# A change to a kernel

A Trainium2 kernel in Tile. Each change is traced through the code before it is run; then its result is given, and at the end why.

## The inputs

From the reference program:

~~~python
D_MODEL = 1024
BATCH = 1
SEQ = 256
DEPTH = 2
N_EVEN = (DEPTH + 1) // 2
N_ODD = DEPTH // 2
A_QK_DIM = 64
A_V_DIM = 2 * A_QK_DIM
A_WIDTH = D_MODEL // 2
A_HEADS = A_WIDTH // A_V_DIM
ROPE_DIM = A_QK_DIM // 4
ROPE_THETA = 500000.0
Q_BLOCK = 128
B_WIDTH = D_MODEL // 2
B_HEADS = 8
B_HEAD_DIM = B_WIDTH // B_HEADS
CONV_WIDTH = 4
LRU_C = 8.0
IN_WIDTH = 3 * A_WIDTH + 2 * B_WIDTH
POOL_WINDOWS = (2, 4, 8, 16)
POOL_GROUPS = len(POOL_WINDOWS)
POOL_GROUP_DIM = D_MODEL // POOL_GROUPS
FFN_DIM = 2816
N_EXPERTS = 8
TOP_K = 2
EXPERT_DIM = 3584
NORM_EPS = 1e-6
SUBLN_EPS = 1e-5
kernel_name = "hybrid_diffattn_rglru_pool_moe"
~~~

The reference program's inputs, by name, type and shape:

~~~text
x: float32 [1, 256, 1024]
ln_mix_even: float32 [1, 1024]
w_in_even: float32 [1, 1024, 2560]
lam_q1: float32 [1, 64]
lam_k1: float32 [1, 64]
lam_q2: float32 [1, 64]
lam_k2: float32 [1, 64]
subln_g: float32 [1, 128]
conv_w: float32 [1, 4, 512]
conv_b: float32 [1, 512]
rg_wa: float32 [1, 8, 64, 64]
rg_ba: float32 [1, 8, 64]
rg_wx: float32 [1, 8, 64, 64]
rg_bx: float32 [1, 8, 64]
rg_lam: float32 [1, 512]
w_out_even: float32 [1, 1024, 1024]
ln_ffn_even: float32 [1, 1024]
ffn_wg: float32 [1, 1024, 2816]
ffn_wu: float32 [1, 1024, 2816]
ffn_wd: float32 [1, 2816, 1024]
ln_mix_odd: float32 [1, 1024]
pool_w: float32 [1, 4, 256, 256]
pool_scale: float32 [1, 1024]
ln_ffn_odd: float32 [1, 1024]
router_w: float32 [1, 1024, 8]
moe_wg: float32 [1, 8, 1024, 3584]
moe_wu: float32 [1, 8, 1024, 3584]
moe_wd: float32 [1, 8, 3584, 1024]
final_g: float32 [1024]
~~~

## The kernel

This version passes the check below. Parts that the changes do not touch are left out, as marked.

~~~python
import math
from contextlib import ExitStack
import numpy as np
import concourse.bass as bass
import concourse.tile as tile
from concourse import mybir
from concourse._compat import with_exitstack
F32 = mybir.dt.float32
F32R = mybir.dt.float32r
BF16 = mybir.dt.bfloat16
I32 = mybir.dt.int32
U32 = mybir.dt.uint32
AF = mybir.ActivationFunctionType
OP = mybir.AluOpType
AX = mybir.AxisListType
P = 128
S = 256
D = 1024
KD = D // P
NT = S // P
W = 2048
H = 4
FFN = 2816
FC = FFN // 256
E = 8
ED = 3584
EC = ED // 256
WINDOWS = (2, 4, 8, 16)
# ... lines 29 to 34 stand in the diff
LAM_INIT = 0.8 - 0.6 * math.exp(-0.3 * 0)
C_MASK, C_TRI, C_ONE, C_IOTA, C_ROPE, C_BAND = 0, 128, 256, 384, 512, 576
NB = 3 * 4 * P
C_END = C_BAND + NB
Q_LNE, Q_LNF, Q_LNO, Q_LNR, Q_SUB, Q_CW, Q_CB, Q_BA, Q_BX, Q_LAM = 0, 8, 16, 24, 32, 33, 49, 53, 57, 61
Q_ID = 65
Q_END = Q_ID + P
R_FG, R_PS, R_LQ = 0, D, 2 * D
R_END = 2 * D + 256
@with_exitstack
def hybrid_kernel(ctx, tc, x, cst, prm, row, gate, rtr, w_in, w_out, w_gu, w_dn, w_pool, m_gu, m_dn, out):
    nc = tc.nc
    act, dve, pool, pe, sp = nc.scalar, nc.vector, nc.gpsimd, nc.tensor, nc.sync
    ctx.enter_context(tc.manual_schedule())
    keep = ctx.enter_context(tc.tile_pool(name="keep", bufs=1))
    raws = ctx.enter_context(tc.tile_pool(name="raws", bufs=RA))
    halves = ctx.enter_context(tc.tile_pool(name="halves", bufs=HB))
    ps = ctx.enter_context(tc.tile_pool(name="ps", bufs=1, space=bass.MemoryType.PSUM))
    def bank(tag, name):
        return ps.tile([P, 512], F32, tag=tag, name=name, bufs={"acc": 4, "gu": 3, "tp": 1}[tag])
    h = keep.tile([P, NT, D], F32, name="h")
    cs = keep.tile([P, C_BAND], F32, name="cs")
    pr = keep.tile([P, Q_END], F32, name="pr")
    act.dma_start(pr, prm)
    sp.dma_start(h[:, :, 0:512], x.rearrange("(t p) d -> p t d", p=P)[:, :, 0:512])
    ident = pr[:, Q_ID:Q_ID + P]
    junk = keep.tile([P, D // 2], BF16, name="junk")
    warm = keep.tile([P, 2], F32, name="warm")
    pool.memset(warm, 0.0)
    dve.memset(junk, 0.0)
    act.activation(warm, warm, AF.Copy)
    def keep_warm(n, src):
        b = bank("gu", "warm")
        for _ in range(n):
            pe.matmul(b[:, 0:src.shape[-1]], src[:, 0:P], src, start=True, stop=True)
    keep_warm(WARM[2], junk)
    order = [("in", w_in[i]) for i in range(10)]
    order += [("out", w_out[i]) for i in range(4)]
    for c in range(FC + 1):
        if c < FC:
            order += [("gu", w_gu[2 * c]), ("gu", w_gu[2 * c + 1])]
        if c > 0:
            order += [("dn", w_dn[c - 1])]
    order += [("pool", w_pool[0])]
    for n in range(E * EC + 1):
        if n < E * EC:
            order += [("mgu", m_gu[2 * n]), ("mgu", m_gu[2 * n + 1])]
# ... lines 82 to 103 stand in the diff
                s_ = slice(a * W // cut, (a + 1) * W // cut)
# ... lines 105 to 120 stand in the diff
    def run_quarters(parts, splits, jobs, eng):
        for q, mms in enumerate(parts):
            for job in jobs.get(q, ()):
                job()
            for piece, a in splits.get(q, ()):
                split_half(piece, a, eng)
            for job in jobs.get(q + 0.5, ()):
                job()
            for dst, l, r, start, stop in mms:
                l, r = (v_() if callable(v_) else v_ for v_ in (l, r))
                pe.matmul(dst, l, r, start=start, stop=stop)
    def run_piece(products, jobs=None, when=(0, 2), eng=None):
        i = at["piece"]
        at["piece"] += 1
# ... lines 135 to 148 stand in the diff
        if scale is None:
            act.activation(dh, src, AF.Copy)
            dve.tensor_sub(dl, src, dh.bitcast(F32))
        else:
            act.activation(dh, src, AF.Copy, scale=scale)
            dve.scalar_tensor_tensor(dl, src, scale, dh.bitcast(F32), op0=OP.mult, op1=OP.subtract)
    nwt = keep.tile([P, 2, 8], F32, name="nwt")
    def rstd_steps(dst, v_):
        t_ = nwt[:, 1, 0:v_.shape[-1]]
        return [lambda: dve.tensor_scalar(dst.bitcast(I32), v_.bitcast(I32), -0.5, float(0x5F1FFFF9), op0=OP.mult, op1=OP.add),
                lambda: dve.scalar_tensor_tensor(t_, dst, -0.703952253, dst, op0=OP.mult, op1=OP.mult),
                lambda: dve.tensor_mul(t_, t_, v_),
                lambda: dve.scalar_tensor_tensor(dst, t_, 0.703952253 * 2.38924456, dst, op0=OP.add, op1=OP.mult),
# ... lines 162 to 165 left out
    ssq = keep.tile([P, NT, 2], F32, name="ssq")
    rs = keep.tile([P, NT], F32, name="rs")
    idb = keep.tile([P, P], BF16, name="idb")
    def squares(j, ts=range(NT), src=h):
        for t in ts:
            act.activation(junk, src[:, t, j * 512:(j + 1) * 512], AF.Square, scale=1.0 / 32, accum_out=ssq[:, t, j:j + 1])
    def rs_steps():
        v_ = nwt[:, 0, 0:NT]
        return [lambda: dve.scalar_tensor_tensor(v_, ssq[:, :, 0], 1e-6, ssq[:, :, 1], op0=OP.add, op1=OP.add)] + rstd_steps(rs, v_)
# ... lines 175 to 177 left out
    def new_xt(name):
        return [keep.tile([P, KD, S], F32R, tag="x" + p, name=name + p, bufs=2) for p in "hl"]
    def transpose_pair(kk):
        b = bank("gu", f"xt{kk}").rearrange("p (k s) -> p k s", k=2)
        for k2 in range(2):
            for t in range(NT):
                k = 2 * kk + k2
                pe.transpose(b[:, k2, t * P:(t + 1) * P], h[:, t, k * P:(k + 1) * P], ident)
        return b
    def halve_pair(kk, b, dst, gain, between=None):
        ks = [(2 * kk + k2, b[:, k2, :]) for k2 in range(2)]
        for k, src in ks:
            act.activation(dst[0][:, k, :], src, AF.Copy, scale=gain[:, k:k + 1])
        for k, src in ks:
            dve.scalar_tensor_tensor(dst[1][:, k, :], src, gain[:, k:k + 1], dst[0][:, k, :].bitcast(F32),
                                     op0=OP.mult, op1=OP.subtract)
            for step in (between or ())[:3]:
# ... lines 195 to 201 stand in the diff
            dve.tensor_scalar(rows_["dg"][:, t, :], ident, rs[:, t:t + 1], None, op0=OP.mult)
    def rs_row_b():
        b = bank("tp", "rsr")
        for t in range(NT):
            pe.matmul(b[:, t * P:(t + 1) * P], cs[:, C_ONE:C_ONE + P], rows_["dg"][:, t, :], start=True, stop=True)
        act.activation(rsr, b[:, 0:S], AF.Copy)
    load_to(2)
    rows_ = {}
    with tc.tile_pool(name="mix", bufs=1) as mx:
        load_to(3)
        lq = mx.tile([P, 256], F32, name="lq")
        sp.dma_start(lq, row[:, R_LQ:R_END].to_broadcast([P, 256]))
        load_to(4)
        sp.dma_start(cs, cst[:, 0:C_BAND])
        gw = mx.tile([P, 4, 2, P], F32, name="gw")
        sp.dma_start(gw, gate)
        load_to(RA)
# ... lines 219 to 221 left out
        bs = [transpose_pair(kk) for kk in range(2)]
        for kk in range(2):
            halve_pair(kk, bs[kk], xt, lne)
        split_half(0, 0)
        def rest_of_x():
            bs = [transpose_pair(kk) for kk in range(2, 4)]
            split_half(0, 1, dve)
            squares(0)
            for kk in range(2):
                halve_pair(kk + 2, bs[kk], xt, lne)
            split_half(1, 0)
            squares(1)
            split_half(1, 1)
# ... lines 235 to 237 left out
        xb = mx.tile([P, 4, S + 4], F32, name="xb")
# ... lines 239 to 250 left out
        def prepare_more():
            act.activation(z, z, AF.Exp, scale=-1.0)
# ... lines 253 to 268 left out
        def prepare_c():
            pool.tensor_tensor(lv[:, 4:5], lv[:, 3:4], lv[:, 2:3], op=OP.subtract)
            pool.tensor_scalar(nlam, lv[:, 4:5], -LAM_INIT, None, op0=OP.add)
            pool.tensor_scalar(gs8, pr[:, Q_SUB:Q_SUB + 1], 1.0 - LAM_INIT, None, op0=OP.mult)
            pool.tensor_copy(idb, ident)
# ... lines 274 to 278 left out
        def channels(b):
            return P, lambda w: [(b[:, c, :], w(KD * c + k)[u], xt[t_][:, k, :], k == 0 and i == 0, k == KD - 1 and i == 2)
                                 for c in range(2) for i, (u, t_) in enumerate(PARTS) for k in range(KD)]
        def first_channels(bs):
            return P, lambda w: [(bs[c][:, 0:S], w(2 * k + c)[u], xt[t_][:, k, :], k == 0 and i == 0, k == KD - 1 and i == 2)
                                 for k4 in range(2) for i, (u, t_) in enumerate(PARTS) for c in range(2)
                                 for k in range(4 * k4, 4 * k4 + 4)]
        def tokens(bs, a):
            return 512, lambda w: [(bs[t], xt[t_][:, 4 * a + k, t * P:(t + 1) * P], w(k)[u], 4 * a + k == 0 and i == 0,
                                    4 * a + k == KD - 1 and i == 2)
                                   for k in range(4) for i, (u, t_) in enumerate(PARTS) for t in range(NT)]
        def ch_bank(nm):
            return bank("acc", nm).rearrange("p (c s) -> p c s", c=2)
        cv = mx.tile([P, 4, S], F32, name="cv")
        qk = mx.tile([P, NT, 2, 512], F32, name="qk")
        v = mx.tile([P, NT, 512], F32, name="v")
        qkT = [mx.tile([P, H, S], F32, name=f"{n}T") for n in "qk"]
        def xb_out(ch, b):
            dve.tensor_tensor(xb[:, ch, 4:], b, rsr, op=OP.mult)
        def conv(ch):
            act.activation(cv[:, ch, :], xb[:, ch, 4:], AF.Identity, bias=pr[:, Q_CB + ch:Q_CB + ch + 1],
                           scale=pr[:, Q_CW + 12 + ch:Q_CW + 13 + ch])
            for j in range(3):
                i = Q_CW + j * 4 + ch
                dve.scalar_tensor_tensor(cv[:, ch, :], xb[:, ch, 1 + j:1 + j + S], pr[:, i:i + 1], cv[:, ch, :],
                                         op0=OP.mult, op1=OP.add)
        ri = mx.tile([P, 2, 4, S], F32, name="ri")
        gbank = {}
        def gates_a(g, cc):
            b = gbank[g, cc] = bank("gu", f"g{g}{cc}").rearrange("p (c s) -> p c s", c=2)
# ... lines 309 to 316 left out
        la = mx.tile([P, 4, S], F32, name="la")
        th = mx.tile([P, 4, S], F32, name="th")
        a2, rec = ri[:, 0], th
        fl = "p c s -> p (c s)"
        def lru_a():
            for ch in range(4):
                act.activation(la[:, ch, :], ri[:, 0, ch, :], AF.Exp, scale=nsp[:, ch:ch + 1])
                act.activation(th[:, ch, :], ri[:, 0, ch, :], AF.Tanh, scale=psp[:, ch:ch + 1])
# ... lines 325 to 334 left out
        def qk_out(bs, a, t):
            act.activation(qk[:, t, a, :], bs[t], AF.Copy, scale=rs[:, t:t + 1])
        def v_out(bs, t):
            act.activation(v[:, t, :], bs[t], AF.Copy, scale=rs[:, t:t + 1])
        def rope(t, a):
# ... lines 340 to 342 left out
            co = cs[:, r0:r0 + 16].rearrange("p (o c) -> p o c", o=1).to_broadcast([P, 8, 16])
            dve.tensor_tensor(r_[:, 0], q8, co, op=OP.mult)
            for half in range(2):
                sn = cs[:, r0 + 16 + 8 * half:r0 + 24 + 8 * half].rearrange("p (o c) -> p o c", o=1).to_broadcast([P, 8, 8])
# ... lines 347 to 349 left out
        def qkT_a(a, hp):
            b = qb[a, hp] = bank("gu", f"qkT{a}{hp}").rearrange("p (h s) -> p h s", h=2)
            for h2 in range(2):
                for t in range(NT):
                    hd = 2 * hp + h2
                    pe.transpose(b[:, h2, t * P:(t + 1) * P], qk[:, t, a, hd * P:(hd + 1) * P], ident)
# ... lines 356 to 362 left out
        def scores_a(g):
            t, h0, hs = GROUPS[g]
            nk = (t + 1) * P
            bb = sb[g] = [bank("gu" if g == 1 else "acc", f"sc{t}{h0}{m}") for m in range(2)]
# ... lines 367 to 372 left out
        def scores_b(g):
            t, h0, hs = GROUPS[g]
            for m in range(2):
                gs = slice(4 * m + h0, 4 * m + h0 + hs)
                dve.tensor_reduce(mxs[:, t, gs], sb[g][m].rearrange("p (h s) -> p h s", h=hs), axis=AX.X, op=OP.max)
            for m in range(2):
                gs = slice(4 * m + h0, 4 * m + h0 + hs)
                dve.tensor_scalar(nmx[:, t, gs], mxs[:, t, gs], -0.125, None, op0=OP.mult)
        def scores_c(g):
            t, h0, hs = GROUPS[g]
            nk = (t + 1) * P
            for i in range(hs):
                e = es[t, h0 + i] = mx.tile([P, 2, S], F32, name="ex", bufs=4)
                for m in range(2):
                    c = 4 * m + h0 + i
                    act.activation(e[:, m, 0:nk], sb[g][m][:, i * nk:(i + 1) * nk], AF.Exp, bias=nmx[:, t, c:c + 1],
                                   scale=0.125, accum_out=sums[:, t, c:c + 1])
# ... lines 390 to 450 left out
        F = lambda f, *a: (lambda: f(*a))
# ... lines 452 to 461 left out
        run_piece(tokens(bk, 0), {0: [F(qk_out, bq, 0, 0), F(rope, 0, 0), F(qk_out, bq, 0, 1), F(rope, 1, 0),
                                      F(gates_a, 0, 1)],
                                  1: [F(gates_b, 0, 1), F(gates_a, 1, 0)], 2: [F(gates_b, 1, 0), F(gates_a, 1, 1)],
                                  3: [F(gates_b, 1, 1), lru_a]})
        run_piece(tokens(bk, 1), {1: [F(qkT_a, 0, 0)], 2: [F(qkT_a, 0, 1), F(qkT_b, 0, 0)], 3: [F(qkT_b, 0, 1), lru_b]})
        g0, g1 = ch_bank("g0"), ch_bank("g1")
        run_piece(channels(g0), {0: [F(qk_out, bk, 1, 0), F(rope, 0, 1), F(qk_out, bk, 1, 1), F(rope, 1, 1)], 1: [lru_c],
                                 3: [lru_d, F(qkT_a, 1, 0)]})
        run_piece(channels(g1), {0: [F(qkT_a, 1, 1), F(qkT_b, 1, 0), F(qkT_b, 1, 1), F(gb_a, g0[:, 0, :], 0), F(gb_a, g0[:, 1, :], 1)],
                                 1: [F(gb_b, 0)],
                                 2: [F(scores_a, 0), F(gb_b, 1)], 3: [F(scores_b, 0)]})
        bv = [bank("acc", f"v{t}") for t in range(NT)]
        run_piece(tokens(bv, 0), {0: [F(gb_a, g1[:, 0, :], 2), F(gb_a, g1[:, 1, :], 3)], 0.5: [F(scores_a, 1), F(scores_c, 0)],
                                  1: [F(scores_b, 1)], 2.5: [F(scores_c, 1), F(scores_d, 0)], 3: [F(scores_a, 2)]})
        run_piece(tokens(bv, 1), {0: [F(weights_a, 0), F(scores_b, 2)],
                                  0.5: [F(scores_c, 2), F(scores_d, 1), F(weights_b, 0, dve.tensor_copy)],
                                  1: [F(gb_b, 2)], 2.5: [F(scores_d, 2), F(gb_b, 3)]})
        late_jobs[0] = {0: [F(weights_a, 1), F(v_out, bv, 0), F(v_out, bv, 1)], 1: [F(weights_b, 1, act.copy), F(weights_a, 2)],
                        2: [F(values_a, 0), F(weights_b, 2, act.copy)], 3: [F(values_b, 0), F(values_a, 1)]}
        late_jobs[1] = {0: [F(values_b, 1), values_c], 2: [F(values_d, 0), F(values_d, 1)],
                        3: [F(outT_a, 0), F(outT_a, 1), F(outT_b, 0), F(outT_b, 1)]}
        acc, het = {}, {}
        def out_products(pc):
            if pc == 0:
                for n in range(2):
                    for t in range(NT):
                        acc[t, n] = bank("acc", f"wo{t}{n}")
            k0 = (4, 6, 0, 2)[pc]
            return 512, lambda w: [(acc[t, n], mt[t_][:, k0 + k, t * P:(t + 1) * P], w(2 * n + k)[u],
                                    pc == 0 and k == 0 and i == 0, pc == 3 and k == 1 and i == 2)
                                   for n in range(2) for t in range(NT) for k in range(2) for i, (u, t_) in enumerate(PARTS)]
        for pc in range(2):
            run_piece(out_products(pc), late_jobs[pc])
    late = ctx.enter_context(tc.tile_pool(name="late", bufs=1))
    rawb = ctx.enter_context(tc.tile_pool(name="rawb", bufs=RB))
    work_ctx = ExitStack()
    work = work_ctx.enter_context(tc.tile_pool(name="work", bufs=2))
    xt = new_xt("xf")
    def add_half(n, t):
        hv = h[:, t, n * 512:(n + 1) * 512]
        dve.tensor_add(hv, hv, acc[t, n])
    def norm_pair(kk, gain, dst, between=()):
        halve_pair(kk, transpose_pair(kk), dst, gain, between)
    run_piece(out_products(2))
    lnf = pr[:, Q_LNF:Q_LNF + 8]
    run_piece(out_products(3), {2.5: [F(add_half, 0, 0)], 3: [F(add_half, 0, 1), F(norm_pair, 0, lnf, xt)]})
    norm_pair(1, lnf, xt)
    rt_ = late.tile([P, 7, NT, E], F32, name="rt_")
    lg, rank, cmb, pos, off, tmp8, sgn = (rt_[:, i] for i in range(7))
    gt = late.tile([P, 3, NT], F32, name="gt")
    cnt = late.tile([P, E], F32, name="cnt")
    most = late.tile([P, 1], I32, name="most")
    mskb = late.tile([P, NT, E], BF16, name="mskb")
    sc4 = late.tile([P, NT, E, 4], F32R, name="sc4")
    iota = cs[:, C_IOTA:C_IOTA + P]
    trib = late.tile([P, 2, P], BF16, name="trib")
    ahead = late.tile([P, NT, E, 2, E], BF16, name="ahead")
    lower = late.tile([P, NT, E, E], BF16, name="lower")
    rw = late.tile([P, KD, E], F32, name="rw")
    ba = late.tile([P, W], F32R, tag="band", name="ba").rearrange("p (b g s) -> p b g s", g=4, s=P)
    bah, bal = ba[:, 0:3], ba[:, 3]
    def load_late():
        sp.dma_start(rw, rtr)
        ps_ = late.tile([P, D], F32, tag="hl", name="ps_")
        sp.dma_start(ps_, row[:, R_PS:R_PS + D].to_broadcast([P, D]))
        rows_["ps"] = ps_.rearrange("p (a g c) -> p a g c", a=2, g=2)
        bn = late.tile([P, NB], F32, tag="hh", name="bn")
        sp.dma_start(bn, cst[:, C_BAND:C_END])
        rows_["band"] = bn.rearrange("p (b g s) -> p b g s", g=4, s=P)
    def bands():
        for i in range(3):
            pool.tensor_copy(bah[:, i], rows_["band"][:, i])
        pool.tensor_tensor(bal, rows_["band"][:, 0], bah[:, 0].bitcast(F32), op=OP.subtract)
# ... lines 535 to 537 left out
        i8 = iota[:, 0:E]
        for t in range(NT):
            dve.tensor_tensor(lower[:, t], i8.rearrange("p (a b) -> p a b", a=1).to_broadcast([P, E, E]),
                              i8.rearrange("p (a b) -> p a b", b=1).to_broadcast([P, E, E]), op=OP.is_lt)
    def scale_pool(a):
        v_ = raw[MOE0 - 1][:, a * W // 2:(a + 1) * W // 2].rearrange("p (g k c) -> p g k c", g=2, k=2)
        for k in range(2):
            pool.tensor_tensor(v_[:, :, k, :], v_[:, :, k, :], rows_["ps"][:, a], op=OP.mult)
    def gate_up(bs, first):
        if first:
            return P, lambda w: [(bs[g], w(2 * k + g)[u], xt[t_][:, k, :], k == 0 and i == 0, k == KD - 1 and i == 2)
                                 for k4 in range(2) for g in range(2) for i, (u, t_) in enumerate(PARTS)
                                 for k in range(4 * k4, 4 * k4 + 4)]
        return P, lambda w: [(bs[g], w(KD * g + k)[u], xt[t_][:, k, :], k == 0 and i == 0, k == KD - 1 and i == 2)
                             for g in range(2) for i, (u, t_) in enumerate(PARTS) for k in range(KD)]
    def down(c):
        ht = het.pop(c)
        if c == 0:
            for n in range(2):
                for t in range(NT):
                    acc[t, n] = bank("acc", f"dn{t}{n}")
        return 512, lambda w: [(acc[t, n], ht[t_][:, k, t * P:(t + 1) * P], w(2 * n + k)[u], c == 0 and k == 0 and i == 0,
                                c == FC - 1 and k == 1 and i == 2)
                               for n in range(2) for t in range(NT) for k in range(2) for i, (u, t_) in enumerate(PARTS)]
    def hidden(j, bs, eng=pool):
        c, k = divmod(j, 2)
        if k == 0:
            het[c] = [work.tile([P, 2, S], F32R, name=n, bufs=2) for n in ("heth", "hetl")]
        th_, tl_ = het[c]
        gu = work.tile([P, 2, S], F32, name="gu_", bufs=1)
        sg = work.tile([P, S], F32, name="sg", bufs=1)
        he = work.tile([P, S], F32, name="he", bufs=1)
        for g in range(2):
            dve.tensor_tensor(gu[:, g, :], bs[g], rsr, op=OP.mult)
        act.activation(sg, gu[:, 0, :], AF.Silu)
        eng.tensor_tensor(he, sg, gu[:, 1, :], op=OP.mult)
        act.activation(th_[:, k, :], he, AF.Copy)
        eng.tensor_tensor(tl_[:, k, :], he, th_[:, k, :].bitcast(F32), op=OP.subtract)
# ... lines 576 to 578 left out
    first = [[bank("acc", f"gu{j}{g}")[:, 0:S] for g in range(2)] for j in range(2)]
    run_two([gate_up(bs, True) for bs in first],
            {0: [load_late], 1: [F(norm_pair, 2, lnf, xt), F(norm_pair, 3, lnf, xt)], 1.5: [F(squares, 0)], 2.5: [F(squares, 1)],
             3.5: [finish_rs, F(rs_row_a, work)]})
    for j in range(2, 2 * FC):
        b = bank("gu", f"gu{j}")
        bs = [b[:, g * S:(g + 1) * S] for g in range(2)]
        if j == 2:
            jobs = {2: [rs_row_b], 3.5: [F(hidden, 0, first[0], dve)]}
        elif j == 3:
            jobs = {0.5: [F(hidden, 1, first[1], dve)], 2.5: [F(hidden, 2, prev)]}
        else:
            jobs = {0.5: [F(hidden, j - 1, prev)]}
        if j == 5:
            jobs[1] = [bands]
        if j == 2 * FC - 1:
            jobs[2] = [F(scale_pool, 0), F(scale_pool, 1)]
        run_piece(gate_up(bs, False), jobs)
        prev = bs
        if j == 2 * FC - 1:
            more_slots([Again(keep.tile([P, W], F32, tag="xl", name="spare", bufs=2))])
        if j % 2:
            run_piece(down(j // 2 - 1), {0: [F(hidden, j, bs, dve)]} if j == 2 * FC - 1 else None)
# ... lines 602 to 604 left out
    run_piece(down(FC - 1), {1.5: [F(add_half, 0, 0)], 2: [F(squares, 0, (0,))], 2.5: [F(add_half, 0, 1)],
                             3: [F(squares, 0, (1,)), F(add_half, 1, 0), F(squares, 1, (0,))]}, (0,), pool)
    tb = [transpose_pair(kk) for kk in range(2)]
    add_half(1, 1)
    tb.append(transpose_pair(2))
    halve_pair(0, tb[0], xp, lno)
    squares(1, (1,))
# ... lines 612 to 615 left out
    split_half(MOE0, 1, pool)
    work_ctx.close()
    work = ctx.enter_context(tc.tile_pool(name="experts", bufs=2))
    more_slots([work.tile([P, W], F32, tag="y", name="once1", bufs=1)])
    hh, hl = (late.tile([P, NT, D], F32R, tag=t_, name=t_) for t_ in ("hh", "hl"))
    pz, pd = {}, {}
    for n in range(2):
        for t in range(NT):
            pz[t, n] = bank("acc", f"pw{t}{n}")
    pool_products = 256, lambda w: [(pz[t, n][:, g2 * 256:(g2 + 1) * 256], xp[t_][:, 4 * n + 2 * g2 + k2, t * P:(t + 1) * P],
                                     w(4 * n + 2 * g2 + k2)[u], k2 == 0 and i == 0, k2 == 1 and i == 2)
                                    for n in range(2) for t in range(NT) for g2 in range(2) for k2 in range(2)
                                    for i, (u, t_) in enumerate(PARTS)]
    def mixed_out(t, n):
        ns = slice(n * 512, (n + 1) * 512)
        halve(hh[:, t, ns], hl[:, t, ns], pz[t, n], rs[:, t:t + 1])
    def band(t, n):
        b = pd[t, n] = bank("acc", f"pd{t}{n}")
        for g2 in range(2):
            g = 2 * n + g2
            gs = slice(g * 256, (g + 1) * 256)
# ... lines 637 to 641 left out
            for i, (l, r) in enumerate(terms):
                pe.matmul(b[:, g2 * 256:(g2 + 1) * 256], l, r, start=i == 0, stop=i == len(terms) - 1)
    def band_out(t, n):
        hv = h[:, t, n * 512:(n + 1) * 512]
        dve.tensor_add(hv, hv, pd[t, n])
    run_piece(pool_products, {1: [F(norm_pair, 3, lno, xp)], 1.5: [F(mixed_out, 0, 0)],
                              2.5: [F(mixed_out, 1, 0)], 3.5: [F(mixed_out, 0, 1)]}, eng=pool)
    hT = keep.tile([P, KD, S], F32, tag="xh", name="hT", bufs=2)
    mixed_out(1, 1)
    def logits(b):
        for t in range(NT):
            for k in range(KD):
                pe.matmul(b[:, t * E:(t + 1) * E], hT[:, k, t * P:(t + 1) * P], rw[:, k, :], start=k == 0, stop=k == KD - 1)
    ones = cs[:, C_ONE:C_ONE + P].bitcast(BF16)
# ... lines 656 to 664 stand in the diff
    act.copy(hT[:, 0:2, :], tb[0])
    for t in range(NT):
        band_out(t, 1)
    dve.tensor_copy(hT[:, 2:4, :], tb[1])
    tb = [transpose_pair(kk) for kk in range(2, 4)]
    act.copy(hT[:, 4:6, :], tb[0])
    dve.tensor_copy(hT[:, 6:8, :], tb[1])
# ... lines 672 to 678 stand in the diff
    other, own = (lg.rearrange("p t (a b) -> p t a b", **{n: 1}).to_broadcast([P, NT, E, E]) for n in "ab")
    dve.tensor_tensor(ahead[:, :, :, 0, :], other, own, op=OP.is_equal)
    dve.tensor_tensor(ahead[:, :, :, 1, :], other, own, op=OP.is_gt)
    dve.tensor_tensor(ahead[:, :, :, 0, :], ahead[:, :, :, 0, :], lower, op=OP.mult)
    dve.tensor_reduce(rank, ahead, axis=AX.XY, op=OP.add)
    dve.tensor_scalar(mskb, rank, 1.5, None, op0=OP.is_lt)
    pp_ = bank("acc", "pos")
    pe.matmul(pp_[:, 0:E], trib[:, 0, :], mskb[:, 0, :], start=True, stop=True)
    pe.matmul(pp_[:, E:2 * E], trib[:, 1, :], mskb[:, 0, :], start=True, stop=False)
    pe.matmul(pp_[:, E:2 * E], trib[:, 0, :], mskb[:, 1, :], start=False, stop=True)
    for t in range(NT):
        pe.matmul(pp_[:, 2 * E:3 * E], trib[:, 1, :], mskb[:, t, :], start=t == 0, stop=t == NT - 1)
    keep_warm(WARM[1], ones)
    dve.tensor_scalar(off, mskb, 512.0, -512.0, op0=OP.mult, op1=OP.add)
    squares(1)
    def slot_scalars_a():
        dve.tensor_copy(cnt, pp_[:, 2 * E:3 * E])
# ... lines 696 to 699 left out
        dve.tensor_mul(gt[:, 0], gt[:, 0], rs)
    def slot_scalars_b():
        act.activation(gt[:, 1], gt[:, 0], AF.Tanh, scale=0.5)
        one8 = cs[:, C_ONE:C_ONE + E]
        for t in range(NT):
            dve.tensor_scalar(sc4[:, t, :, 0], one8, rs[:, t:t + 1], None, op0=OP.mult)
        for t in range(NT):
            dve.scalar_tensor_tensor(sc4[:, t, :, 1], one8, rs[:, t:t + 1], sc4[:, t, :, 0].bitcast(F32), op0=OP.mult, op1=OP.subtract)
        for t in range(NT):
            dve.scalar_tensor_tensor(cmb[:, t, :], sgn[:, t, :], gt[:, 1, t:t + 1], mskb[:, t, :], op0=OP.mult, op1=OP.add)
        for t in range(NT):
            dve.tensor_scalar(tmp8[:, t, :], cmb[:, t, :], rs[:, t:t + 1], 0.5, op0=OP.mult, op1=OP.mult)
# ... lines 712 to 716 left out
    xe = [keep.tile([P, 2, KD, P], F32R, tag="x" + "hl"[i], name=f"xe{i}", bufs=2) for i in range(2)]
    lnr = pr[:, Q_LNR:Q_LNR + 8]
    selT, scl, sel = {}, {}, {}
    def gather_a(e):
        s_ = sel[e] = late.tile([P, NT, P], F32R, tag="sel", name="sel", bufs=2)
        for t in range(NT):
            dve.tensor_scalar(s_[:, t, :], iota, pos[:, t, e:e + 1], None, op0=OP.is_equal)
    gb_ = {}
    def gather_b(e, kk, s_=None):
        s_ = (sel[e] if s_ is None else s_).bitcast(F32)
        b = gb_[kk] = bank("acc", f"xe{kk}").rearrange("p (k s) -> p k s", s=P)
        for k2 in range(2):
            k = 2 * kk + k2
            for t in range(NT):
                pe.matmul(b[:, k2], h[:, t, k * P:(k + 1) * P], s_[:, t], start=t == 0, stop=t == NT - 1)
    def gather_c(e, kk):
        x_ = xe[e % 2]
        for k2 in range(2):
            k = 2 * kk + k2
            act.activation(x_[:, 0, k, :], gb_[kk][:, k2], AF.Copy, scale=lnr[:, k:k + 1])
            dve.scalar_tensor_tensor(x_[:, 1, k, :], gb_[kk][:, k2], lnr[:, k:k + 1], x_[:, 0, k, :].bitcast(F32),
                                     op0=OP.mult, op1=OP.subtract)
    yt = {}
    def slots_a(e, s_=None):
        b = bank("tp", f"st{e}")
        for t in range(NT):
            pe.transpose(b[:, t * P:(t + 1) * P], (sel[e] if s_ is None else s_)[:, t, :].bitcast(F32), ident)
        if not yt:
            yt[0] = work.tile([P, 4, 512], F32R, tag="y", name="yt", bufs=1)
        selT[e] = yt[0][:, 2, e % 2 * S:(e % 2 + 1) * S]
        act.copy(selT[e], b[:, 0:S])
    def slots_b(e, s_=None, s4=None):
        b = bank("tp", f"sl{e}")
        for t in range(NT):
            pe.matmul(b[:, 0:4], (sel[e] if s_ is None else s_)[:, t, :], sc4[:, t, e, :] if s4 is None else s4[:, t, :],
                      start=t == 0, stop=t == NT - 1)
        s2 = scl[e] = work.tile([P, 2, 3], F32, tag="scl", name="scl", bufs=2)
        dve.tensor_copy(s2[:, :, 0:2], b[:, 0:4].rearrange("p (a b) -> p a b", b=2))
        dve.tensor_tensor(s2[:, :, 2], s2[:, :, 0], s2[:, :, 1], op=OP.add)
    yparts, ycc = {}, {}
    def scatter_a(e, n, y, pool_=None):
        yparts[e, n] = [yt[0][:, i] for i in range(2)] if pool_ is None else \
# ... lines 759 to 774 stand in the diff
                               for k in range(4) for i, (u, t_) in enumerate(PARTS)]
    def down_products(bs, ht, first, last):
        return 512, lambda w: [(bs[j], ht[t_][:, k, :], w(2 * j + k)[u], first and k == 0 and i == 0, last and k == 1 and i == 2)
                               for j in range(2) for k in range(2) for i, (u, t_) in enumerate(PARTS)]
    def expert_down(n):
        e, c = divmod(n, EC)
        if c == 0:
            ycc[e] = [bank("acc", f"y{e}{i}") for i in range(2)]
        return down_products(ycc[e], het.pop(n), c == 0, c == EC - 1)
    def expert_hidden_a(n, e, b):
        sg = work.tile([P, 256], F32, name="sg", bufs=1)
        he = het[n] = sg
        s2 = scl[e][:, :, 2]
        act.activation(sg, b[:, 0:256], AF.Silu, scale=s2[:, 0:1])
        dve.scalar_tensor_tensor(he, sg, s2[:, 1:2], b[:, 256:512], op0=OP.mult, op1=OP.mult)
    def expert_hidden_b(n):
        b = bank("tp", f"mt{n}").rearrange("p (k s) -> p k s", k=4)
        for k2 in range(2):
            pe.transpose(b[:, k2, :], het[n][:, k2 * P:(k2 + 1) * P], ident)
        het[n] = b
    def expert_hidden_c(n):
        b = het[n]
        het[n] = [work.tile([P, 2, P], F32R, name=t_, bufs=2) for t_ in ("heth", "hetl")]
        halve(*het[n], b[:, 0:2, :])
    split_half(MOE0 + 2, 0, pool)
    dve.tensor_add(pos, off, pp_[:, 0:2 * E].rearrange("p (t e) -> p t e", t=NT))
    gather_a(0)
    for kk in range(2):
# ... lines 803 to 808 stand in the diff
        jobs = [{}, {}, {}]
        def do(piece, q, f, *a):
            jobs[piece].setdefault(q, []).append(F(f, *a))
        if n == 0:
            for kk in range(2, 4):
                do(0, 0, gather_b, 0, kk)
                do(0, 0, gather_c, 0, kk)
            do(0, 1, finish_rs)
# ... lines 817 to 884 stand in the diff
        n = W // 2 // width
        parts = []
        for a in range(2):
            s_ = slice(a * W // 2, (a + 1) * W // 2)
            hi, lo = (halves.tile([P, W // 2], F32R, tag=tag, name="over" + tag) for tag in ("hi", "lo"))
            act.activation(hi, r[:, s_], AF.Copy)
            dve.tensor_tensor(lo, r[:, s_], hi.bitcast(F32), op=OP.subtract)
            parts.append((hi, lo))
        return lambda b: [x_[:, b % n * width:(b % n + 1) * width] for x_ in parts[b // n]]
    def run(products, src):
        width, mms = products
        for dst, l, r, start, stop in mms(whole(src, width)):
            pe.matmul(dst, l, r, start=start, stop=stop)
    def rest_of(e):
        s_ = late.tile([P, NT, P], F32R, tag="sel", name="sel", bufs=2)
        s4 = work.tile([P, NT, 4], F32R, name="s4", bufs=1)
        y = rawb.tile([P, W], F32, tag="raw", name="y")[:, 0:D].rearrange("p (j c) -> p j c", j=2)
        dve.memset(y, 0.0)
        for t in range(NT):
            dve.tensor_scalar(s_[:, t, :], iota, pos[:, t, bass.ds(e, 1)], -128.0, op0=OP.subtract, op1=OP.is_equal)
            dve.tensor_copy(s4[:, t, :], sc4[:, t, bass.ds(e, 1), :].bitcast(F32))
        for kk in range(KD // 2):
            gather_b(0, kk, s_)
            gather_c(0, kk)
        slots_a(0, s_)
        slots_b(0, s_, s4)
        with tc.For_i(0, EC, 1) as c:
            b = bank("gu", "go")
            for a in range(2):
                run(expert_gate_up(b, xe[0], a), m_gu[(e * EC + c) * 2 + a])
            expert_hidden_a(0, 0, b)
            expert_hidden_b(0)
            expert_hidden_c(0)
            bs = [bank("acc", f"yo{j}") for j in range(2)]
            run(down_products(bs, het.pop(0), True, True), m_dn[e * EC + c])
            for j in range(2):
# ... lines 921 to 932 stand in the diff
    i = np.arange(P)
    c[:, C_MASK:C_MASK + P] = np.where(i[None, :] <= i[:, None], 0.0, NEG)
    c[:, C_TRI:C_TRI + P] = i[:, None] < i[None, :]
    c[:, C_ONE:C_ONE + P] = 1.0
    c[:, C_IOTA:C_IOTA + P] = i[None, :]
    inv = np.float32(500000.0) ** (-np.arange(0, 16, 2, dtype=np.float32) / np.float32(16))
    for t in range(NT):
        ang = ((i + t * P).astype(np.float32)[:, None] * inv[None, :]).astype(np.float32)
        co, si = np.cos(ang), np.sin(ang)
        c[:, C_ROPE + 32 * t:C_ROPE + 32 * t + 32] = np.concatenate([co, co, -si, si], 1)
    src, dst = np.arange(S)[:, None], np.arange(S)[None, :]
    bands = [[], [], []]
    for w in WINDOWS:
        inside = (src <= dst) & (src > dst - w)
        a = inside / np.minimum(dst + 1, w) - (src == dst)
        for i, (r, q) in enumerate(((0, 0), (0, P), (P, P))):
            bands[i].append(a[r:r + P, q:q + P])
# ... lines 950 to 956 left out
def wide_rows(w):
    return w.reshape(-1, 2, P, 2, 512).transpose(0, 2, 3, 1, 4).reshape(-1, P, W)
def channel_pairs(w):
    return w.reshape(KD, P, -1, 2, P).transpose(2, 1, 3, 0, 4).reshape(-1, P, W)
def by_row(w):
    return w.reshape(-1, P, 2, KD, P).transpose(0, 1, 3, 2, 4).reshape(-1, P, W)
def layout(i):
# ... lines 964 to 968 left out
    row = np.concatenate([g["final_g"].ravel(), g["pool_scale"].ravel(),
                          g["lam_q1"].ravel(), g["lam_q2"].ravel(), g["lam_k1"].ravel(), g["lam_k2"].ravel()])[None]
    gate = np.zeros((P, 4, 2, P), np.float32)
    for n, w in enumerate((g["rg_wa"][0], g["rg_wx"][0])):
# ... lines 973 to 980 left out
    def pair(a, b):
        n = a.shape[-1] // 256
        both = np.stack([a.reshape(2, 4, P, n, 256), b.reshape(2, 4, P, n, 256)], 4)
        return both.transpose(3, 0, 2, 1, 4, 5).reshape(2 * n, P, W)
    both = np.stack([g[n][0].reshape(KD, P, 2 * FC, P) for n in ("ffn_wg", "ffn_wu")], 0)
    w_gu = both.transpose(3, 2, 0, 1, 4).reshape(2 * FC, P, W)
    w_gu = np.concatenate([by_row(w_gu[:2]), w_gu[2:]], 0)
    w_dn = wide_rows(g["ffn_wd"][0])
    w_pool = g["pool_w"][0].reshape(4, 2, P, 256).transpose(2, 0, 1, 3).reshape(1, P, W)
    m_gu = np.concatenate([pair(g["moe_wg"][0, e], g["moe_wu"][0, e]) for e in range(E)], 0)
    m_dn = wide_rows(g["moe_wd"][0].reshape(E * ED, D))
    rtr = g["router_w"][0].reshape(KD, P, E).transpose(1, 0, 2)
    r = {"x": g["x"][0], "cst": constants(), "prm": prm, "row": row, "gate": gate, "rtr": rtr, "w_in": w_in,
         "w_out": w_out, "w_gu": w_gu, "w_dn": w_dn, "w_pool": w_pool, "m_gu": m_gu, "m_dn": m_dn}
    return {k: np.ascontiguousarray(v) for k, v in r.items()}
def kernel(**inputs):
# ... lines 997 to 1000 left out
    for name, a in layout(inputs).items():
        arrays[f"in_{name}"] = a
        args.append(nc.dram_tensor(f"in_{name}", a.shape, mybir.dt.from_np(a.dtype), kind="ExternalInput").ap())
    o = nc.dram_tensor("out_0", (S, D), F32, kind="ExternalOutput").ap()
# ... lines 1005 to 1007 left out
    return np.asarray(r.results[0]["out_0"]).reshape(1, S, D)
~~~

## The check

Each version is built for the chip and then run in the instruction-level simulator with its race detector on. The run must end, and the outputs must be finite and agree with the reference within bounds. A version can fail by a data race, a semaphore race, a deadlock, NaN or inf, wrong values, a read of memory that it has not written, or a refusal by the build. The simulator fills memory that was never written with NaN and refuses most reads of bytes that still belong to an earlier tile. Tile gives a tile its slot at its first write; tiles of one tag take their slots in the order in which the code first writes them, while other ready work may be reordered; a deadlock over slots is found when the kernel is built.

## Change 1, to the kernel above

~~~diff
--- before.py
+++ after.py
@@ -29,6 +29,7 @@
 NEG = -1.0e30
 RA, RB, HB = 5, 5, 5
 WARM = (10, 8, 8)
+NEAR = 20
 MOE0 = 10 + 4 + 3 * FC + 1
 PARTS = ((0, 0), (0, 1), (1, 0))
 HALLEY = math.sqrt(3 / 8)
@@ -82,22 +83,22 @@
         if n > 0:
             order += [("mdn", m_dn[n - 1])]
     raw, split, at = {}, {}, {"load": 0, "piece": 0}
-    slots = [raws] * RA
+    slots = [(raws, None)] * RA
     class Again:
         def __init__(self, t):
             self.t = t
         def tile(self, *a, **k):
             return self.t
     def more_slots(new):
-        slots[:0] = new
+        slots[:0] = [(s_, None) for s_ in new]
     def load_to(n):
         while at["load"] < min(n, len(order)):
             i = at["load"]
-            r = slots.pop(0)
+            r = slots.pop(0)[0]
             if hasattr(r, "tile"):
-                slots.append(r)
+                slots.append((r, i))
                 r = r.tile([P, W], F32, tag="raw", name=f"raw{i}")
-            cut = 2 if i < 2 or i == len(order) - 1 else 1
+            cut = 2 if i < 2 else 4 if i == len(order) - 1 else 1
             for a in range(cut):
                 if i == 0 and a:
                     sp.dma_start(h[:, :, 512:1024], x.rearrange("(t p) d -> p t d", p=P)[:, :, 512:1024])
@@ -105,16 +106,25 @@
                 sp.dma_start(r[:, s_], order[i][1][:, s_])
             raw[i] = r
             at["load"] += 1
+    def load_free():
+        while slots[0][1] is None or (slots[0][1], 1) in split:
+            load_to(at["load"] + 1)
+            if at["load"] == len(order):
+                break
     def on_pool(i, a):
-        return a and (i < 17 or MOE0 + 2 <= i < MOE0 + 12 or i > MOE0 and i % 3 == 1)
+        return a and i < len(order) - 12 and (i < 17 or MOE0 + 2 <= i < MOE0 + 12 or i > MOE0 and i % 3 == 1)
     def split_half(i, a, eng=None):
         if i >= len(order) or (i, a) in split:
             return
         s_ = slice(a * W // 2, (a + 1) * W // 2)
         r = raw[i][:, s_]
         hi, lo = split[i, a] = [halves.tile([P, W // 2], F32R, tag=tag, name=f"{tag}{i}{a}") for tag in ("hi", "lo")]
-        act.activation(hi, r, AF.Copy)
-        (eng or (pool if on_pool(i, a) else dve)).tensor_tensor(lo, r, hi.bitcast(F32), op=OP.subtract)
+        n = W // 2 if i < len(order) - 4 else W // 4
+        eng = eng or (pool if on_pool(i, a) else dve)
+        for q in range(0, W // 2, n):
+            act.activation(hi[:, q:q + n], r[:, q:q + n], AF.Copy)
+            (pool if n < W // 2 and (a, q) == (1, 0) else eng).tensor_tensor(lo[:, q:q + n], r[:, q:q + n], hi[:, q:q + n].bitcast(F32),
+                                                                   op=OP.subtract)
     def blocks(i, width):
         n = W // 2 // width
         return lambda b: [lambda u=u: split[i, b // n][u][:, b % n * width:(b % n + 1) * width] for u in range(2)]
@@ -135,14 +145,15 @@
         width, mms = products
         mms = mms(blocks(i, width))
         n = len(mms) // 4
-        load_to(i + 1 + len(slots))
-        run_quarters([mms[q * n:(q + 1) * n] for q in range(4)], {q: [(i + 2, a)] for a, q in enumerate(when)}, jobs or {}, eng)
+        load_free()
+        after = 2 if i < len(order) - NEAR else 1
+        run_quarters([mms[q * n:(q + 1) * n] for q in range(4)], {q: [(i + after, a)] for a, q in enumerate(when)}, jobs or {}, eng)
     def run_two(products, jobs):
         i = at["piece"]
         at["piece"] += 2
         m = [mms(blocks(i + j, width)) for j, (width, mms) in enumerate(products)]
         n = len(m[0]) // 2
-        load_to(i + 1 + len(slots))
+        load_free()
         run_quarters([m[j][a * n:(a + 1) * n] for a in range(2) for j in range(2)],
                      {2 * j + a: [(i + 2 + j, a)] for j in range(2) for a in range(2)}, jobs, None)
     def halve(dh, dl, src, scale=None):
@@ -195,7 +206,7 @@
                 step()
             if between:
                 del between[:3]
-    rsr = keep.tile([P, S], F32, name="rsr")
+    rsr = keep.tile([P, S], F32, tag="row", name="rsr")
     def rs_row_a(p):
         rows_["dg"] = p.tile([P, NT, P], F32, tag="dg", name="dg", bufs=1)
         for t in range(NT):
@@ -656,9 +667,10 @@
     for n in range(2):
         for t in range(NT):
             band(t, n)
+    load_free()
     more_slots([Again(late.tile([P, W], F32, tag=t_, name="spare" + t_)) for t_ in ("band", "hl")]
                + [late.tile([P, W], F32, tag="hh", name="once2")])
-    load_to(MOE0 + 2 + len(slots))
+    load_free()
     for t in range(NT):
         band_out(t, 0)
     tb = [transpose_pair(kk) for kk in range(2)]
@@ -672,7 +684,7 @@
     lgb = bank("tp", "lg")
     logits(lgb)
     more_slots([Again(keep.tile([P, W], F32, tag="xh", name="spare3", bufs=2))])
-    load_to(MOE0 + 2 + len(slots))
+    load_free()
     keep_warm(WARM[0], ones)
     squares(0)
     dve.tensor_copy(lg, lgb[:, 0:NT * E].rearrange("p (t e) -> p t e", t=NT))
@@ -759,16 +771,18 @@
             [pool_.tile([P, W // 2], F32R, tag=t_, name="y" + t_)[:, 0:512] for t_ in ("hi", "lo")]
         halve(*yparts[e, n], y)
     ho = {}
-    def scatter_b(e, n, t):
-        b = bank("acc", f"sc{t}{n}")
+    def scatter_b(e, n, ts=range(NT), tags=("acc", "acc")):
+        bs = {t: bank(tags[t], f"sc{t}{n}") for t in ts}
         for i in range(2):
-            pe.matmul(b, selT[e][:, t * P:(t + 1) * P], yparts[e, n][i], start=i == 0, stop=i == 1)
+            for t in ts:
+                pe.matmul(bs[t], selT[e][:, t * P:(t + 1) * P], yparts[e, n][i], start=i == 0, stop=i == 1)
         src = ho.get(0, h)
         if 1 not in ho:
             ho[1] = late.tile([P, NT, D], F32, tag="hh", name="ho")
         ns = slice(n * 512, (n + 1) * 512)
-        dve.tensor_add(ho[1][:, t, ns], src[:, t, ns], b)
-        if (e, n, t) == (0, 1, 1):
+        for t in ts:
+            dve.tensor_add(ho[1][:, t, ns], src[:, t, ns], bs[t])
+        if (e, n) == (0, 1) and NT - 1 in ts:
             ho[0] = ho[1]
     def expert_gate_up(b, x_, a):
         return 512, lambda w: [(b, x_[:, t_, 4 * a + k], w(k)[u], 4 * a + k == 0 and i == 0, 4 * a + k == KD - 1 and i == 2)
@@ -803,6 +817,12 @@
         gather_b(0, kk)
         gather_c(0, kk)
     N = E * EC
+    fr = keep.tile([P, S], F32, tag="row", name="fr")
+    def final_gain(j):
+        rows_[j] = bank("acc", f"fg{j}")
+        for i in range(2):
+            pe.matmul(rows_[j][:, i * S:(i + 1) * S], ident[0:4, 2 * j + i:2 * j + i + 1].to_broadcast([4, P]), fr[0:4], start=True,
+                      stop=True)
     last = len(order) - 1
     for n in range(N):
         e, c = divmod(n, EC)
@@ -817,68 +837,69 @@
             do(0, 2.5, slot_scalars_a)
             do(1, 0.5, slot_scalars_b)
         if n == 1:
-            do(0, 1, slots_b, 0)
-            do(0, 1.5, expert_hidden_a, 0, e, prev)
-            do(1, 1, expert_hidden_b, 0)
-            do(1, 2, expert_hidden_c, 0)
+            do(0, 3, slots_b, 0)
+            do(0, 3.5, expert_hidden_a, 0, e, prev)
+            do(1, 2, expert_hidden_b, 0)
+            do(1, 3, expert_hidden_c, 0)
         elif n:
             do(0, 1, expert_hidden_b, n - 1)
             do(0, 2, expert_hidden_c, n - 1)
         if n == 2:
             do(2, 1, counted)
+        if e == E - 1 and c in (4, 5):
+            do(2, 2, final_gain, c - 4)
         if c == 1 and e > 0:
             do(0, 1, scatter_a, e - 1, 0, ycc[e - 1][0])
-            do(1, 1, scatter_b, e - 1, 0, 0)
-            do(1, 3, scatter_b, e - 1, 0, 1)
+            do(1, 1, scatter_b, e - 1, 0, (0,))
+            do(1, 3, scatter_b, e - 1, 0, (1,))
             do(2, 1, scatter_a, e - 1, 1, ycc[e - 1][1])
         if c == 2 and e > 0:
-            do(0, 3, scatter_b, e - 1, 1, 0)
-            do(1, 1, scatter_b, e - 1, 1, 1)
+            do(0, 3, scatter_b, e - 1, 1, (0,))
+            do(1, 1, scatter_b, e - 1, 1, (1,))
         if c == 10:
             do(2, 1, slots_a, e)
-        if e + 1 < E and 4 <= c < 11:
-            if c == 4:
+        if e + 1 < E and c >= 8:
+            if c == 8:
                 do(2, 2, gather_a, e + 1)
-            elif c < 9:
-                do(1, 2, gather_b, e + 1, c - 5)
-                do(2, 0, gather_c, e + 1, c - 5)
-            elif c == 9:
-                do(1, 1, slots_b, e + 1)
+            elif c < 13:
+                do(1, 2, gather_b, e + 1, c - 9)
+                do(2, 0, gather_c, e + 1, c - 9)
+            else:
+                do(1, 3, slots_b, e + 1)
         b = bank("gu", f"mg{n}")
         run_piece(expert_gate_up(b, xe[e % 2], 0), jobs[0])
-        run_piece(expert_gate_up(b, xe[e % 2], 1), jobs[1], (0, 2) if n < N - 1 else ())
+        run_piece(expert_gate_up(b, xe[e % 2], 1), jobs[1])
         jobs[2].setdefault(0, []).insert(0, F(expert_hidden_a, n, e, b))
+        if n == EC:
+            sp.dma_start(fr[0:4], row[:, R_FG:R_FG + D].rearrange("o (j c) -> (o j) c", j=4))
         if n == N - 1:
-            do(2, 2, expert_hidden_b, n)
+            do(2, 3, expert_hidden_b, n)
             do(2, 3, expert_hidden_c, n)
-            do(2, 3, split_half, last, 0)
-            do(2, 3, split_half, last, 1)
         if n:
-            run_piece(expert_down(n - 1), jobs[2])
+            run_piece(expert_down(n - 1), jobs[2], (0, 2 if n < N - 1 else 3))
         prev = b
     e = E - 1
-    def norm_out(scattered=lambda j, t: None):
-        hg = raws.tile([P, W], F32, tag="raw", name="ho").rearrange("p (t d) -> p t d", t=NT)
+    def norm_out(start=lambda: None):
+        o = raws.tile([P, W], F32, tag="raw", name="out").rearrange("p (t d) -> p t d", t=NT)
+        js = [slice(j * 512, (j + 1) * 512) for j in range(2)]
+        start()
         for j in range(2):
-            js = slice(j * 512, (j + 1) * 512)
-            for t in range(NT):
-                scattered(j, t)
-                squares(j, (t,), ho[0])
-                pool.tensor_tensor(hg[:, t, js], ho[0][:, t, js], rows_["fg"][:, js], op=OP.mult)
+            squares(j, src=ho[0])
+        dve.tensor_tensor(o[:, 0, js[0]], ho[0][:, 0, js[0]], rows_[0], op=OP.mult)
         finish_rs()
+        for t in range(NT):
+            for j in range(2):
+                if t or j:
+                    dve.scalar_tensor_tensor(o[:, t, js[j]], ho[0][:, t, js[j]], rs[:, t:t + 1], rows_[j], op0=OP.mult, op1=OP.mult)
+                else:
+                    act.activation(o[:, t, js[j]], o[:, t, js[j]], AF.Copy, scale=rs[:, t:t + 1])
+                sp.dma_start(out[t * P:(t + 1) * P, js[j]], o[:, t, js[j]])
+    def scatter_last():
+        scatter_a(e, 1, ycc[e][1], halves)
         for j in range(2):
-            js = slice(j * 512, (j + 1) * 512)
-            for t in range(NT):
-                if t:
-                    act.activation(hg[:, t, js], hg[:, t, js], AF.Copy, scale=rs[:, t:t + 1])
-                else:
-                    dve.tensor_scalar(hg[:, t, js], hg[:, t, js], rs[:, t:t + 1], None, op0=OP.mult)
-                sp.dma_start(out[t * P:(t + 1) * P, js], hg[:, t, js])
-    rows_["fg"] = raws.tile([P, W], F32, tag="raw", name="fg")[:, 0:D]
-    sp.dma_start(rows_["fg"], row[:, R_FG:R_FG + D].to_broadcast([P, D]))
+            scatter_b(e, j, tags=("gu", "tp" if j else "gu"))
     run_piece(expert_down(N - 1), {2.5: [F(scatter_a, e, 0, ycc[e][0], halves)]})
-    scatter_a(e, 1, ycc[e][1], halves)
-    norm_out(lambda j, t: scatter_b(e, j, t))
+    norm_out(scatter_last)
     def whole(src, width):
         r = raws.tile([P, W], F32, tag="raw", name="over")
         sp.dma_start(r, src)
@@ -921,12 +942,13 @@
                 dve.tensor_add(y[:, j], y[:, j], bs[j])
         for j in range(2):
             scatter_a(0, j, y[:, j])
-            for t in range(NT):
-                scatter_b(0, j, t)
+            scatter_b(0, j)
     many = nc.values_load(most[0:1, 0:1], min_val=0, max_val=S)
     with tc.If(many > P):
         with tc.For_i(0, E, 1) as e_:
             rest_of(e_)
+        for j in range(2):
+            final_gain(j)
         norm_out()
 def constants():
     c = np.zeros((P, C_END), np.float32)
~~~

### Trace

1. Hunks in order.
- NEAR=20 is a new constant.
- `slots` holds (provider, last piece) pairs, and `load_free` replaces the `load_to(i+1+len(slots))` calls. The last piece is loaded in four DMAs.
- `split_half` works in two sub-ranges for the last four pieces, with one of them on `pool`. `on_pool` stops 12 pieces from the end.
- `run_piece` splits i+1 instead of i+2 from piece L-20 on, where L=len(order).
- `rsr` moves to keep tag "row", shared with the new `fr`.
- `load_free` is placed around the late `more_slots` calls.
- `scatter_b` takes a list of t and bank tags.
- `final_gain` builds the gain row in two "acc" banks.
- Gathers move to c=8..12 and slots_b to c=13, and the n=1 jobs shift later.
- `norm_out` is rewritten with tile "out". The "fg" and "ho" raws tiles go.

2. Loading. Can a load overwrite a piece not yet split, or a split meet an unloaded `raw[i]`? The first five slots hold pieces 0..4. A load into a slot that already holds a piece is emitted only when `(slots[0][1], 1) in split`, and half 0 is always split before half 1. At the start of an ordinary piece i, pieces up to i+1 are split, so the head becomes i+2 and the count is i+2+len. The old count was i+1+len, so at such a piece loads come no later. If `load_free` does nothing at the first run_piece, pieces 2 and 3 are already loaded. At piece 2, pieces up to 3 are split, so 5..8 load before split 5 is needed. Entries are appended in load order, so the head is always the oldest. The loop ends by `if at["load"] == len(order): break`. `slots` never empties, because pools are re-appended.

3. Extra slots. `more_slots` gives None entries at the head, and these load at the next `load_free`. "band", "hl" and "hh" are first rewritten after the four `band(t, n)` calls, which are the last reads of ba, hl and hh. The new `load_free()` before them puts the ordinary loads ahead on the SP queue, and those wait only on splits already emitted. MOE0 and MOE0+1 have both halves split by then (`split_half(MOE0, 1, pool)`, and piece MOE0-1 for MOE0+1). The later count is therefore MOE0+2+len, as in the old line. `once2` and `once1` hold pieces roughly a dozen after MOE0, which are split within the first handful of n. Tile "ho" is first written at n=15 and "yt" at n=10, so neither waits on a later split. The line that adds the rawb slots is left out.

4. Is every piece split once `after` falls to 1? Piece L-21 splits L-19. Piece L-20 asks for L-19 again and returns. L-19 splits L-18, and so on until L-2 splits L-1 at q 0 and q 3. L-1 asks for L and returns on `i >= len(order)`. At n=N-1 the second gate piece is L-3 and now uses the default `when`, so L-2 is split. Live halves shrink: two pieces at most, or 4 of the 5 "hi" slots. At the end L-1 holds 2 and scatter_a for n=0 and n=1 takes 2 more.

5. Quarters: W//2=1024 and n=512, so q=0,512. `hi[:, q:q+n]` is written by act, then read by pool or dve. The four DMAs of the last piece are also 512 columns, so every byte of `raw` is covered. `pool` touches only SBUF.

6. Tag "row": both tiles are [P,256] F32 with one slot. The printed reads of rsr are xb_out and hidden, all before the experts, while `fr` is first written by the DMA at n==EC=14. The slot is free by then. The DMA writes 4 rows of 256 and the matmul reads only `fr[0:4]`, so unwritten rows are never read.

7. `final_gain(j)`: out[m,c] = sum over k of ident[k,2j+i]*fr[k,c] = final_g[(2j+i)*256+c], landing at column i*256+c of bank j. That is gain column j*512+i*256+c, as needed. Is the second `start=True` in the same bank harmful? The Trainium skill on PSUM says first_mm clears bits and not data, and the first half is not accumulated again, so it stays. The lhsT has step 0 over 128 columns in fp32 with K=4. The Trainium skill states no bar on that step; one partition dim and one free step is the encodable form.

8. Do four "acc" banks suffice? At e=7, c=1 ycc[7] takes two. ycc[6] and its scatter banks are finished at c=2. No gather runs, because `e + 1 < E` is false. Rows 0 and 1 are taken at c=4 and c=5, so all four are held until scatter_a reads ycc[7], and the two rows until norm_out has read them. The final scatters use `("gu", "tp" if j else "gu")`, giving two gu for j=0 and one gu plus tp for j=1. The gu tag has 3, and the last mg bank was read by expert_hidden_a. The tp bank was freed by expert_hidden_c. No cycle arises. In the If branch, `rest_of` needs at most two acc at once, by which time the old rows have had their last read; final_gain then writes new ones, and `fr` still holds its data.

9. Expert 0, n=1: slots_b at 3, hidden_a at 3.5, hidden_b at piece 1 q2, hidden_c at q3. `expert_down(0)` pops het[0] after that run_piece returns, so it gets the halves. hidden_a(1), which rewrites the single `sg`, comes in jobs[2], after hidden_b(0) read it. EC=14: c=8 gather_a, c=9..12 gathers kk 0..3, c=13 slots_b(e+1). xe of e+1 is complete before n=(e+1)*14, and scl is written before its first use. "sel" has 2 slots: sel[e] is read by slots_a at c=10 and sel[e+1] is new at c=8. sel[e-1] was last read one expert earlier.

10. scatter_b: ts=(0,) then (1,) for e=0, n=1. ho[0] is set only at ts=(1,), after src=h was used for t=0, so no contribution is counted twice. In rest_of, src and destination are the same tile, as an in-place add. The two t chains interleave in different banks, so first_mm of one leaves the other's bits.

11. norm_out: all of ho is final after `start()`. squares fills ssq[:, :, 0:2] and finish_rs forms rs. Block (0,0) is ho*gain then times rs on act; the rest are (ho*rs)*gain. Each has one PSUM input, which VectorE allows. All four blocks of `out` are written. The raws slot for "out" follows split pieces, and no later load wants it.

12. Forecast: no fault was found. The riskiest new access is the pair of gain banks held in "acc" beside ycc[7]. It is closed by the "gu"/"tp" tags in scatter_last and by `e + 1 < E`. Some doubt remains over the step-0 stationary operand and the left-out lines. A pass is expected.

Verdict before the run: it passes the check (chance of passing: 82 in 100).

### Result

The version passed the check.

## Why change 1 passed

A near version was refused by the build:

~~~text
ValueError: I-12503 (InstTensorTensor): ins[1], tensor 'fg0_12356', is in PSUM, which the Pool engine (nc.gpsimd) cannot read or write, and the compiler refuses it. Issue this instruction on nc.vector or nc.scalar, or give it a tensor in SBUF
  line 1025, in kernel: hybrid_kernel(tc, *args, o)
  line 901, in hybrid_kernel: norm_out(scatter_last)
  line 889, in norm_out: pool.tensor_tensor(o[:, t, js[0]], ho[0][:, t, js[0]], rows_[0], op=OP.mult)
~~~

From that version to this one (the hunks that bear on the fault; 4 others are left out):

~~~diff
--- before.py
+++ after.py
@@ -772,6 +772,6 @@
         halve(*yparts[e, n], y)
     ho = {}
-    def scatter_b(e, n, ts=range(NT)):
-        bs = {t: bank("acc", f"sc{t}{n}") for t in ts}
+    def scatter_b(e, n, ts=range(NT), tags=("acc", "acc")):
+        bs = {t: bank(tags[t], f"sc{t}{n}") for t in ts}
         for i in range(2):
             for t in ts:
@@ -818,7 +818,10 @@
         gather_c(0, kk)
     N = E * EC
+    fr = keep.tile([P, S], F32, tag="row", name="fr")
     def final_gain(j):
-        rows_[j] = bank("gu", f"fg{j}")
-        pe.matmul(rows_[j], ident[0:2, j:j + 1].to_broadcast([2, P]), yt[0][0:2, 3].bitcast(F32), start=True, stop=True)
+        rows_[j] = bank("acc", f"fg{j}")
+        for i in range(2):
+            pe.matmul(rows_[j][:, i * S:(i + 1) * S], ident[0:4, 2 * j + i:2 * j + i + 1].to_broadcast([4, P]), fr[0:4], start=True,
+                      stop=True)
     last = len(order) - 1
     for n in range(N):
@@ -886,16 +886,17 @@
         for j in range(2):
             squares(j, src=ho[0])
-        for t in range(NT):
-            pool.tensor_tensor(o[:, t, js[0]], ho[0][:, t, js[0]], rows_[0], op=OP.mult)
+        dve.tensor_tensor(o[:, 0, js[0]], ho[0][:, 0, js[0]], rows_[0], op=OP.mult)
         finish_rs()
         for t in range(NT):
-            act.activation(o[:, t, js[0]], o[:, t, js[0]], AF.Copy, scale=rs[:, t:t + 1])
-            dve.scalar_tensor_tensor(o[:, t, js[1]], ho[0][:, t, js[1]], rs[:, t:t + 1], rows_[1], op0=OP.mult, op1=OP.mult)
             for j in range(2):
+                if t or j:
+                    dve.scalar_tensor_tensor(o[:, t, js[j]], ho[0][:, t, js[j]], rs[:, t:t + 1], rows_[j], op0=OP.mult, op1=OP.mult)
+                else:
+                    act.activation(o[:, t, js[j]], o[:, t, js[j]], AF.Copy, scale=rs[:, t:t + 1])
                 sp.dma_start(out[t * P:(t + 1) * P, js[j]], o[:, t, js[j]])
     def scatter_last():
         scatter_a(e, 1, ycc[e][1], halves)
         for j in range(2):
-            scatter_b(e, j)
+            scatter_b(e, j, tags=("gu", "tp" if j else "gu"))
     run_piece(expert_down(N - 1), {2.5: [F(scatter_a, e, 0, ycc[e][0], halves)]})
     norm_out(scatter_last)
~~~

The easiest place to break is the rewritten `norm_out`. Before the change, Pool multiplied `ho[0]` by `rows_["fg"]`, an SBUF tile filled by DMA. Now `final_gain` does `rows_[j] = bank("acc", f"fg{j}")`, so the gain row is in PSUM.

Three forms of line keep the new code right. `dve.tensor_tensor(o[:, 0, js[0]], ho[0][:, 0, js[0]], rows_[0], op=OP.mult)` puts the first product on VectorE. The other three blocks go through `dve.scalar_tensor_tensor`. ScalarE does not read the gain rows: it squares `ho[0]` and rescales block (0, 0) of `o`, both in SBUF. Each of these VectorE instructions has one PSUM tensor input.

The near version had `pool.tensor_tensor(o[:, t, js[0]], ho[0][:, t, js[0]], rows_[0], op=OP.mult)`, and the build refused I-12503 because `ins[1]`, 'fg0_12356', is in PSUM. The deciding rule, that Pool cannot read or write PSUM, is stated by the message and by the Trainium skill's PSUM page.

The move of the rows from "gu" to "acc" is a separate difference. `tags=("gu", "tp" if j else "gu")` keeps the last scatters out of the held "acc" banks. No shown run tests what happens without it.

On a chip. No chip run of this version is shown, and a pass in the simulator leaves that open.

The trace in hindsight. The forecast was right. Step 11 decided it: "Each has one PSUM input, which VectorE allows". It did not set out that Pool had read the old gain row; the near version's fault is that Pool still reads that row once it is in PSUM. Recounted: 4 "acc" banks are 2 for `ycc[7]` plus 2 gain rows; the columns are j*512+i*256+c; the last piece's four cuts are 512 columns each. Two details are false, without harm. Step 11 says that no later load wants the slot of "out", but `whole` in the `tc.If` branch loads "over" tiles of the same tag "raw" into `raws`; those can wait for the output DMAs, which the code issues earlier. Step 3's count is low by one: `once1` is popped and not appended again, so its unsplit piece comes on top of MOE0+2+len, and the new code loads one piece further than the old line. The result settles step 7's step-0 stationary operand for the build and simulator, though step 7 rested partly on the skill stating no bar. Step 3 left the rawb slots open, and step 6 could only count printed reads of `rsr`. Whether the run took the `tc.If(many > P)` branch is not shown.

To carry over. When a change moves an operand from an SBUF tile filled by DMA into a PSUM bank, check the engine of every instruction that reads it: Pool cannot, and a VectorE instruction may take only one tensor input from PSUM.
